# A change to a kernel

A Trainium2 kernel in raw Bass. Each change is traced through the code before it is run; then its result is given, and at the end why.

## The inputs

From the reference program:

~~~python
D_MODEL = 1024
BATCH = 1
SEQ = 256
DEPTH = 1
N_MIXERS = 3
N_LAYERS_A = len(range(0, DEPTH, N_MIXERS))
N_LAYERS_B = len(range(1, DEPTH, N_MIXERS))
N_LAYERS_C = len(range(2, DEPTH, N_MIXERS))
RMS_EPS = 1e-6
N_MOD = 6
FFN_HIDDEN = -(-8 * D_MODEL // (3 * 256)) * 256
NSA_HEAD_DIM = 64
NSA_HEADS = D_MODEL // NSA_HEAD_DIM
NSA_KV_GROUPS = 4
NSA_HEADS_PER_GROUP = NSA_HEADS // NSA_KV_GROUPS
CMP_LEN = 32
CMP_STRIDE = 16
CMP_HIDDEN = 2 * NSA_HEAD_DIM
SEL_LEN = 64
SEL_TOPK = 16
WINDOW = 512
NSA_Q_BLOCK = SEL_LEN
NSA_SCALE = NSA_HEAD_DIM ** -0.5
SEL_BIG = 1e9
NSA_IN = NSA_HEADS * NSA_HEAD_DIM + 6 * NSA_KV_GROUPS * NSA_HEAD_DIM + 3 * NSA_HEADS
RWKV_HEAD_DIM = 64
RWKV_HEADS = D_MODEL // RWKV_HEAD_DIM
DECAY_LORA = 64
AAA_LORA = 64
GATE_LORA = 128
RWKV_GN_EPS = 64e-5
POOL_WINDOWS = (2, 4, 8, 16)
POOL_GROUPS = len(POOL_WINDOWS)
POOL_GROUP_DIM = D_MODEL // POOL_GROUPS
kernel_name = "hybrid_nsa_rwkv7_pool_adaln_trunk"
~~~

The reference program's inputs, by name, type and shape:

~~~text
x: float32 [1, 256, 1024]
c: float32 [1, 1024]
ada_w: float32 [1, 1024, 6144]
ada_b: float32 [1, 6144]
norm_mix_w: float32 [1, 1024]
norm_ffn_w: float32 [1, 1024]
ffn_w_gate: float32 [1, 1024, 2816]
ffn_w_up: float32 [1, 1024, 2816]
ffn_w_down: float32 [1, 2816, 1024]
nsa_w_in: float32 [1, 1024, 2608]
nsa_cmp_pos: float32 [1, 2, 32, 64]
nsa_cmp_w1: float32 [1, 2, 2048, 128]
nsa_cmp_w2: float32 [1, 2, 128, 64]
nsa_qk_norm: float32 [1, 4, 64]
nsa_w_out: float32 [1, 1024, 1024]
rwkv_mu: float32 [0, 6, 1024]
rwkv_w_rkv: float32 [0, 3, 1024, 1024]
rwkv_w0: float32 [0, 1024]
rwkv_wd_a: float32 [0, 1024, 64]
rwkv_wd_b: float32 [0, 64, 1024]
rwkv_a0: float32 [0, 1024]
rwkv_wa_a: float32 [0, 1024, 64]
rwkv_wa_b: float32 [0, 64, 1024]
rwkv_wg_a: float32 [0, 1024, 128]
rwkv_wg_b: float32 [0, 128, 1024]
rwkv_k_k: float32 [0, 1024]
rwkv_k_a: float32 [0, 1024]
rwkv_r_k: float32 [0, 16, 64]
rwkv_ln_w: float32 [0, 1024]
rwkv_ln_b: float32 [0, 1024]
rwkv_w_out: float32 [0, 1024, 1024]
pool_w: float32 [0, 4, 256, 256]
pool_b: float32 [0, 1024]
pool_scale: float32 [0, 1024]
~~~

## The kernel

This version passes the check below. Parts that the changes do not touch are left out, as marked.

~~~python
from contextlib import ExitStack
import concourse.bass as bass
from concourse import mybir
F32 = mybir.dt.float32
F32R = mybir.dt.float32r
ALU = mybir.AluOpType
ACT = mybir.ActivationFunctionType
AX_X = mybir.AxisListType.X
P = 128
MASKED = 1e30
HUGE = 3e38
EPS = 1e-6
# ... lines 13 to 19 left out
def trunk_kernel(nc, x, c, ada_w, ada_b, norm_mix_w, norm_ffn_w, w_gate, w_up, w_down,
                 w_in, cmp_pos, cmp_w1, cmp_w2, qk_norm, w_out, out):
    _, SEQ, D = x.shape
    F = w_gate.shape[2]
    DK = qk_norm.shape[2]
    H = w_out.shape[1] // DK
    G = (w_in.shape[2] - H * DK - 3 * H) // (6 * DK)
    HG = H // G
    L = cmp_pos.shape[2]
    STRIDE = L // 2
    NC = (SEQ - L) // STRIDE + 1
    TT = SEQ // P
    KD = D // P
    NP = G // 2
    QD, KV = H * DK, G * DK
    NB = D // 512
    NJ = F // 256
    SCALE = float(DK) ** -0.5
    assert TT == 2 and KD == 8 and NP == 2 and DK == 64 and HG == 4 and L == 32 and F == NJ * 256
    HALF = 1024
    NRAW, NRING = 3, 6
    START = {"c": 0, "s": 4, "w": 8, "gates": 12, "q0": 14, "q1": 18, "out": 22}
    FFN0 = START["out"] + KD
    COLUMN = {"q0": 0, "q1": NP * HG * DK, "c": QD, "s": QD + 2 * KV, "w": QD + 4 * KV, "gates": QD + 6 * KV}
    NAT = {("s", 0): 0, ("s", 1): 1, ("w", 0): 2, ("w", 1): 3, ("q0", 0): 4, ("q0", 1): 5, ("q1", 0): 6, ("q1", 1): 7}
    ROOT = {use: n for n, use in enumerate(
        ["x", ("s", 0), ("s", 1), ("w", 0), ("w", 1), "kc", ("q0", 0), ("q0", 1), ("q1", 0), ("q1", 1),
# ... lines 47 to 53 left out
    def slot_of(j, what):
        if isinstance(j, int):
            return half_at(j, what) % NRING
        return (FFN0 + 5 + BLOCK.index(what)) % NRING
# ... lines 58 to 71 stand in the diff
        if m == Q1_STEP:
            order += [("q", 1, 0), ("q", 1, 1)]
        if m == NS // 2:
            order += [("cs", 1, 0), ("cs", 1, 1)]
# ... lines 76 to 81 left out
    T_AT = {use: n for n, use in enumerate(order)}
    with ExitStack() as ctx:
        def sem(name):
            return ctx.enter_context(nc.semaphore(name))
# ... lines 86 to 92 left out
        def at(name, shape, offset, dt=F32):
            return nc.alloc_sbuf_tensor_at(name, shape, dt, offset=offset)
        def sb(name, shape, dt=F32):
            offset = here[0]
            here[0] += sized(shape)
            return at(name, shape, offset, dt)
        def region(nbytes):
            offset = here[0]
            here[0] += nbytes
            return offset
# ... lines 103 to 114 left out
        c_rep = sb("c_rep", [P, KD, 32])
        rows = sb("rows", [P, 2, 512])
        ada_bias = sb("ada_bias", [P, 512])
        sums = sb("sums", [P, 12, 8])
# ... lines 119 to 121 left out
        qk_col = sb("qk_col", [P, 4])
# ... lines 123 to 129 left out
        qk_nat = sb("qk_nat", [4, 2, DK])
        pos_nat = sb("pos_nat", [2 * STRIDE, 2, DK])
        gel = sb("gel", [P, 2, 60])
        gel_t = sb("gel_t", [P, 2, 60])
        kcT = sb("kcT", [P, G * NC])
        kc_nat = sb("kc_nat", [G * NC, 2, DK])
        vc = sb("vc", [NC, G, DK])
        cmask = sb("cmask", [P, TT * HG, NC])
        cbias = sb("cbias", [P, NP, 2, TT * HG, NC])
        cprob = sb("cprob", [P, NP, 2 * TT * HG, NC])
        cstat = sb("cstat", [P, 4, 2 * TT * HG])
        cdist = sb("cdist", [P, TT, NC])
        kT = sb("kT", [P, NP, 2, SEQ])
        v_nat = sb("v_nat", [P, TT, 2, KV])
        r_q = region(4096)
        q_nat = at("q_nat", [P, TT, 512], r_q)
        gates_t = at("gates_t", [3 * H, SEQ], r_q)
        gm_b = at("gm_b", [P, D], r_q)
        r_qT = region(8192)
        qT = at("qT", [P, NP, TT, HG, P], r_qT)
        r_bias = region(16384)
        bias = at("bias", [P, H, 2 * P], r_bias)
        gf_b = at("gf_b", [P, D], r_bias)
        r_o = region(16384)
        o_hi = at("o_hi", [P, TT, KD, P], r_o, F32R)
        o_lo = at("o_lo", [P, TT, KD, P], r_o + 8192, F32R)
        sq = at("sq", [P, 512], r_o)
# ... lines 157 to 164 stand in the diff
        h_f = at("h_f", [P, KD, SEQ], r_p + 8192)
        NLATE = (4, 3)
        ada_l = [[at(f"ada_late{g}_{i}", [P, 4, 256], (r_p, r_h)[g] + 4096 * i) for i in range(NLATE[g])] for g in range(2)]
        r_pt = region(24576)
# ... lines 169 to 174 stand in the diff
        act_hi = at("act_hi", [P, 2, 256], r_pt + 6144, F32R)
        act_lo = at("act_lo", [P, 2, 256], r_pt + 8192, F32R)
        mixed = at("mixed", [P, 2, 512], r_pt + 10240)
        assert here[0] <= nc.sbuf_usable_end, here[0]
        bank = [ctx.enter_context(nc.psum_tensor(f"bank{i}", [P, 512], F32)) for i in range(8)]
# ... lines 180 to 186 stand in the diff
        consts = sem("consts")
        bias_ready = sem("bias_ready")
        dve = sem("dve")
        own = sem("own")
        pool = sem("pool")
        c_tanh, c_ready, sq_x = sem("c_tanh"), sem("c_ready"), sem("sq_x")
        params_t, cols_ready = sem("params_t"), sem("cols_ready")
        x2_ready, x2_squared, xn2_act = sem("x2_ready"), sem("x2_squared"), sem("xn2_act")
        var_ready, root_ready = sem("var_ready"), sem("root_ready")
        xn_ready, xnT, gates_done = sem("xn_ready"), sem("xnT"), sem("gates_done")
        ada_used, rows_ready, mix_cols = sem("ada_used"), sem("rows_ready"), sem("mix_cols")
        hf_ready, hhi_ready, h_ready = sem("hf_ready"), sem("hhi_ready"), sem("h_ready")
        copied, squared, scaled = sem("copied"), sem("squared"), sem("scaled")
        gates_ready = sem("gates_ready")
        t_filled, t_drained = sem("t_filled"), sem("t_drained")
        gel_sq, gel_in, gel_tanh, gel_ready, kc_sum, kc_ready = (sem(n) for n in ("gel_sq", "gel_in", "gel_tanh", "gel_ready", "kc_sum", "kc_ready"))
        s_ready, max_ready, exp_ready, weight_ready, p_ready = (sem(n) for n in ("s_ready", "max_ready", "exp_ready", "weight_ready", "p_ready"))
        cs_ready, ce_ready, cp_ready = sem("cs_ready"), sem("ce_ready"), sem("cp_ready")
        pv_done, ohi_ready, o_ready = sem("pv_done"), sem("ohi_ready"), sem("o_ready")
        late_used = sem("late_used")
        y_done = sem("y_done")
        xn2_ready, xn2T, h2f_ready, h2hi_ready, h2_ready = (sem(n) for n in ("xn2_ready", "xn2T", "h2f_ready", "h2hi_ready", "h2_ready"))
        th_ready, act_ready, ahi_ready, a_ready = (sem(n) for n in ("th_ready", "act_ready", "ahi_ready", "a_ready"))
        y2_done, out_ready, out_done = sem("y2_done"), sem("out_ready"), sem("out_done")
        def unit_of(n):
            return n // 2
        def raw_half(n, width=HALF):
            return raw[:, unit_of(n) % NRAW, (n % 2) * width:(n % 2 + 1) * width]
        def raw_ffn(what):
            slot = (START["out"] + KD) // 2 % NRAW + "GUD".index(what[0])
# ... lines 217 to 227 left out
        def width_of(n):
            return KD // 2 * 3 * H if START["gates"] <= n < START["q0"] else HALF
        block = ctx.enter_context(nc.Block())
        @block.sync
        def _(sp):
            for t in range(TT):
                sp.dma_start(x_sb[:, t, :], x[0, t * P:(t + 1) * P, :]).then_inc(x_in[t], 16)
            ada_v = ada_w[0].rearrange("(p k) n -> p k n", k=KD)
            def load(u, src, cols_of=2 * HALF, shape=None):
                dst = raw[:, u % NRAW, 0:cols_of]
                if shape:
                    dst = dst.rearrange("p (k n) -> p k n", n=shape)
                sp.dma_start(dst, src).then_inc(raw_in[u % NRAW], 16)
            def free(u):
# ... lines 242 to 250 stand in the diff
                free(u)
                if name == "gates":
                    load(u, w_in_v[:, :, COLUMN[name]:COLUMN[name] + 3 * H], KD * 3 * H, 3 * H)
                else:
                    load(u, w_in_v[:, 4 * part:4 * part + 4, COLUMN[name]:COLUMN[name] + 512], shape=512)
            def load_out(part):
# ... lines 257 to 260 left out
                for a in range(2):
                    sp.dma_start(raw[64 * a:64 * a + 64, u % NRAW, :].rearrange("p (i n) -> p i n", i=2),
                                 v[pr, a, :, i:i + 2, :]).then_inc(raw_in[u % NRAW], 8 * 2)
            def load_late(q):
                g, h, k = q // 16, q // 8 % 2, q % 8
                n, slot = q % 16, q % 16 % NLATE[g]
                if n >= NLATE[g]:
                    sp.wait_ge(late_used, q - NLATE[g] + 1)
                elif g == 0:
                    sp.wait_ge(h_ready, 4)
                else:
                    sp.wait_ge(used, START["out"])
                src = ada_v[:, k, 2048 * (g + 1):2048 * (g + 2)].rearrange("p (j n) -> p j n", j=4)[:, :, 256 * h:256 * h + 256]
                sp.dma_start(ada_l[g][slot][:], src).then_inc(late_in[g][slot], 16)
            for part in range(2):
# ... lines 276 to 281 stand in the diff
            for q in range(2):
                load_late(q)
            load_in("s", 1)
            for q in range(2, 5):
# ... lines 286 to 300 left out
            for part in range(2):
                load_in("q1", part)
            for part in range(3):
                load_out(part)
            def load_ffn(j, what):
                if isinstance(j, int) and j == 0:
                    free(FFN0 // 2 + "GUD".index(what))
                else:
                    last = {"G": (j - 1, "G1"), "U": (j - 1, "U1"), "D": (j, "D1")}[what]
                    if isinstance(j, int) and j == 1 and what != "D":
                        sp.wait_ge(lo_done, half_at(0, last[1]) + 1)
                    else:
                        jj, w = last
                        sp.wait_ge(lo_done, FFN0 + 5 + 6 * (jj - 1) + BLOCK.index(w) + 1)
# ... lines 315 to 322 left out
                sp.dma_start(dst, src).then_inc(raw_in[slot], 16)
# ... lines 324 to 335 left out
            for tt in range(TT):
                for nb in range(NB):
                    sp.wait_ge(out_ready, tt * NB + nb + 1)
                    sp.dma_start(out[0, tt * P:(tt + 1) * P, nb * 512:nb * 512 + 512],
                                 out_sb[:, tt, nb * 512:nb * 512 + 512]).then_inc(out_done, 16)
            sp.wait_ge(out_done, 16 * TT * NB)
        @block.gpsimd
        def _(gp):
            g = nc.gpsimd
            n_pool = [0]
            def link(ins):
                n_pool[0] += 1
                ins.then_inc(pool, 1)
                gp.wait_ge(pool, n_pool[0])
# ... lines 350 to 354 left out
            def root(use, n, parts=P):
                k = ROOT[use]
                gp.wait_ge(var_ready, k + 1)
                g.tensor_tensor(roots[0:parts, k, 0:n], sums[0:parts, k, 0:n], minus_half[0:parts, 0:n], ALU.pow).then_inc(root_ready, 1)
# ... lines 359 to 367 left out
            link(g.memset(cmask[:], 1.0))
            g.affine_select(out=cmask[:].rearrange("p (t i) n -> p t i n", t=TT), in_=cmask[:].rearrange("p (t i) n -> p t i n", t=TT),
                            compare_op=ALU.is_ge, fill=0.0, base=1 - L, pattern=[[P, TT], [0, HG], [-STRIDE, NC]], channel_multiplier=1)
            for pr in range(NP):
                v = cbias[:, pr].rearrange("p a (t i) n -> p a t i n", t=TT)
                for a in range(2):
                    last = g.affine_select(out=v[:, a], in_=v[:, a], compare_op=ALU.is_ge, fill=MASKED, base=1 - L,
                                           pattern=[[P, TT], [0, HG], [-STRIDE, NC]], channel_multiplier=1)
            link(last)
            gp.wait_ge(ada_used, KD)
            link(g.iota(bias[:, H - 1, :], pattern=[[-1, 2 * P]], base=P, channel_multiplier=1,
                        allow_small_or_imprecise_dtypes=True))
            for h in range(H):
                last = g.tensor_scalar(bias[:, h, :], bias[:, H - 1, :], slope[h], 0.0, ALU.mult, ALU.add)
            link(last)
# ... lines 383 to 386 left out
            root(("s", 0), G)
            root(("s", 1), G)
            root(("w", 0), G)
            root(("w", 1), G)
            root("kc", 1, G * NC)
            root(("q0", 0), 2 * HG)
            root(("q0", 1), 2 * HG)
            def normalise(m):
                n = P * (STEPS[m][1] + 1)
                gp.wait_ge(weight_ready, m + 1)
                for ab in range(4):
                    last = g.tensor_scalar(prob[:, m % 4, ab, 0:n], prob[:, m % 4, ab, 0:n], weight[:, m % 4, ab:ab + 1], 1.0,
# ... lines 399 to 405 stand in the diff
            root(("x2", 0), 1)
            root(("x2", 1), 1)
        @block.scalar
        def _(act):
            s = nc.scalar
            act.dma_start(cols[:, C_IN, :], c[0].rearrange("(p k) -> p k", k=KD)).then_inc(c_in, 16)
# ... lines 412 to 428 left out
            def hi(n):
                w = width_of(n)
                act.wait_ge(raw_in[unit_of(n) % NRAW], raw_target(n))
                if n >= NRING:
                    act.wait_ge(used, n - NRING + 1)
                s.activation(w_hi[:, n % NRING, 0:w], raw_half(n, w), ACT.Copy).then_inc(hi_done, 1)
# ... lines 435 to 442 left out
                act.wait_ge(used, n - NRING + 1)
                r = slot_of(j, what)
                s.activation(split_parts(w_hi, r, what), raw_ffn(what), ACT.Copy).then_inc(hi_done, 1)
            def ffn_target(slot, o):
                before = 16 * sum(2 if START["out"] // 2 <= v < FFN0 // 2 else 1 for v in range(slot, FFN0 // 2, NRAW))
                return before + 16 * (o + 1)
            DONE = {name: START[name] + (2 if name == "gates" else 4) for name in START}
            PREV = dict(zip(list(NAT)[1:], list(NAT)))
            def square(name, tt, bk, width):
                act.wait_ge(used, DONE[name])
                if NAT[name, tt] >= 1:
                    act.wait_ge(var_ready, ROOT[PREV[name, tt]] + 1)
                s.activation(sq[:, 0:width], bank[bk][:, 0:width], ACT.Square).then_inc(squared, 1)
# ... lines 456 to 461 stand in the diff
                    act.wait_ge(xnT, i + 1)
                    for k in (2 * i, 2 * i + 1):
                        last = s.activation(h_f[:, k, :], bank[i][:, (k % 2) * 256:(k % 2) * 256 + 256], ACT.Identity,
                                            scale=cols[:, SC_MIX, k:k + 1], bias=cols[:, SH_MIX, k:k + 1])
                    n_own[0] += 1
                    last.then_inc(own, 1)
                    act.wait_ge(own, n_own[0])
# ... lines 469 to 477 stand in the diff
            act.wait_ge(rows_ready, 1)
            load_bias(1)
            act.wait_ge(used, DONE["c"])
            for tt in range(TT):
                s.activation(kcv[:, tt], spread(bank[4 + 2 * tt][:, :].rearrange("p (g d) -> p g d", d=DK), 2, 2), ACT.Copy).then_inc(copied, 1)
            for n in range(7, 12):
                hi(n)
            for tt in range(TT):
                keys("s", tt, tt, 0)
            for n in range(12, 15):
                hi(n)
            act.wait_ge(t_filled, T_AT["hid",] + 1)
            hid = bank[4 + T_AT["hid",] % 2][:, 0:128].rearrange("p (v n) -> p v n", v=2)[:, :, 0:G * NC]
            s.activation(gel_t[:], hid, ACT.Square).then_inc(gel_sq, 1)
            for n in range(15, 16):
                hi(n)
# ... lines 494 to 497 left out
            hi(16)
            act.wait_ge(used, DONE["gates"])
            s.activation(gates_t[:], bank[6][0:3 * H, 0:SEQ], ACT.Tanh, scale=0.5).then_inc(gates_done, 1)
            for n in range(17, 20):
                hi(n)
            act.wait_ge(t_filled, T_AT["cw2",] + 1)
            kcb = bank[4 + T_AT["cw2",] % 2]
            s.activation(kc_nat[:, 0, :], kcb[0:G * NC, 0:DK], ACT.Square, accum_out=sums[0:G * NC, ROOT["kc"], 1:2]).then_inc(kc_sum, 1)
            for n in range(20, 22):
                hi(n)
            for tt in range(TT):
                square("q0", tt, tt, 512)
            act.wait_ge(rows_ready, 2)
# ... lines 511 to 522 left out
                pr, tt = v // TT, v % TT
                act.wait_ge(pv_done, v + 1)
                s.activation(o_hi[:, tt, HG * pr:HG * pr + HG, :], bank[6][:, :].rearrange("p (i n) -> p i n", i=HG),
                             ACT.Copy).then_inc(ohi_ready, 1)
# ... lines 527 to 539 stand in the diff
                    o_part((m - LAG) // HG - 1)
            o_part(NP * TT - 1)
            for n in (28, 29):
                hi(n)
            for what in FIRST_BLOCK[0:3]:
                hi_ffn(0, what)
            for tt in range(TT):
# ... lines 547 to 549 left out
                for nb in range(NB):
                    act.wait_ge(x2_ready, tt * NB + nb + 1)
                    s.activation(xn[:, tt, nb * 512:nb * 512 + 512], x_sb[:, tt, nb * 512:nb * 512 + 512], ACT.Square,
                                 accum_out=sums[:, ROOT["x2", tt], 4 + nb:5 + nb]).then_inc(x2_squared, 1)
                act.wait_ge(root_ready, ROOT["x2", tt] + 1)
                s.activation(xn[:, tt, 512:1024], x_sb[:, tt, 512:1024], ACT.Copy, scale=roots[:, ROOT["x2", tt], 0:1]).then_inc(xn2_act, 1)
# ... lines 556 to 594 left out
        def _(ve):
            v = nc.vector
            n_dve = [0]
            def link(ins):
                n_dve[0] += 1
                ins.then_inc(dve, 1)
                ve.wait_ge(dve, n_dve[0])
            def mean_eps(use, n, size, parts=P):
                v.tensor_scalar(sums[0:parts, ROOT[use], 0:n], sums[0:parts, ROOT[use], 0:n], 1.0 / size, EPS,
                                ALU.mult, ALU.add).then_inc(var_ready, 1)
# ... lines 605 to 612 left out
            v.tensor_copy(c_rep[:], spread(cols[:, C_ACT, :], 2, 32)).then_inc(c_ready, 1)
            ve.wait_ge(root_ready, ROOT["x"] + 1)
            for t in range(TT):
                v.tensor_scalar(xn[:, t, :], x_sb[:, t, :], roots[:, ROOT["x"], t:t + 1], None, ALU.mult).then_inc(xn_ready, 1)
# ... lines 617 to 631 left out
            def rows_of(gr, bk):
                ve.wait_ge(ada_used, KD) if gr == 0 else ve.wait_ge(late_used, 16 * gr)
                ve.wait_ge(bias_in[gr], 64)
                v.tensor_tensor(rows[:, gr % 2, :], bank[bk][:, :], ada_bias[:], ALU.add).then_inc(rows_ready, 1)
# ... lines 636 to 642 left out
            v.scalar_tensor_tensor(out=as_rows(SC_MIX), in0=columns_in(pb, 2), scalar=1.0, in1=as_rows(W_MIX), op0=ALU.add, op1=ALU.mult).then_inc(cols_ready, 1)
# ... lines 644 to 663 left out
            def t_bank(*use):
                ve.wait_ge(t_filled, T_AT[use] + 1)
                return bank[4 + T_AT[use] % 2]
            def drained(*use, ins):
                ins.then_inc(t_drained, 1)
            def spread_blocks(tt, kv):
                b = t_bank("c", tt, kv)
                for a in range(2):
# ... lines 672 to 674 left out
                    src = b[64 * a:64 * a + 64, :].rearrange("p (g n l) -> p g l n", g=G, l=STRIDE)
                    dst = blocks[64 * a:64 * a + 64, kv].rearrange("p l (g n) -> p g l n", g=G)
                    for g in range(G):
                        last = v.tensor_tensor(dst[:, g, :, at_n:at_n + n], src[:, g, :, first:first + n],
                                               spread(pos_col[64 * a:64 * a + 64, kv, :], 2, n), ALU.add)
                drained("c", tt, kv, ins=last)
            def head_sums(name, tt, heads):
                k = NAT[name, tt]
                ve.wait_ge(squared, k + 1)
                link(v.tensor_reduce(sums[:, ROOT[name, tt], 0:heads], sq[:, 0:heads * DK].rearrange("p (h d) -> p h d", d=DK), AX_X, ALU.add))
                v.tensor_scalar(sums[:, ROOT[name, tt], 0:heads], sums[:, ROOT[name, tt], 0:heads], 1.0 / DK, EPS,
                                ALU.mult, ALU.add).then_inc(var_ready, 1)
            def head_scale(name, tt, dst, bk, heads):
                ve.wait_ge(root_ready, ROOT[name, tt] + 1)
                if name[0] != "q":
                    ve.wait_ge(copied, NAT[name, tt] + 3)
                r = roots[:, ROOT[name, tt], 0:heads]
                if name[0] == "q":
                    v.tensor_tensor(dst.rearrange("p (i a d) -> p a i d", a=2, d=DK), bank[bk][:, :].rearrange("p (a i d) -> p a i d", a=2, d=DK),
                                    spread(r.rearrange("p (a i) -> p a i", a=2), 3, DK), ALU.mult).then_inc(scaled, 1)
                else:
                    v.tensor_tensor(dst.rearrange("p (h d) -> p h d", d=DK), bank[bk][:, 0:heads * DK].rearrange("p (h d) -> p h d", d=DK),
                                    spread(r, 2, DK), ALU.mult).then_inc(scaled, 1)
            for n, (tt, kv) in zip((7, 8, 9, 10), ((0, 0), (0, 1), (1, 0), (1, 1))):
# ... lines 699 to 701 left out
            for tt in range(TT):
                head_sums("s", tt, G)
            lo(12)
            for tt in range(TT):
                head_scale("s", tt, k_nat[:, tt, 0, :], tt, G)
            for n in range(13, 15):
                lo(n)
            b = t_bank("hid")
            hid = b[:, 0:128].rearrange("p (v n) -> p v n", v=2)[:, :, 0:G * NC]
            ve.wait_ge(gel_sq, 1)
            link(v.tensor_scalar(gel_t[:], gel_t[:], GELU_A, 1.0, ALU.mult, ALU.add))
            v.tensor_tensor(gel_t[:], gel_t[:], hid, ALU.mult).then_inc(gel_in, 1)
            lo(15)
            ve.wait_ge(gel_tanh, 1)
            link(v.tensor_scalar(gel_t[:], gel_t[:], 0.5, 0.5, ALU.mult, ALU.add))
            v.tensor_tensor(gel[:], gel_t[:], hid, ALU.mult).then_inc(t_drained, 1)
            for tt in range(TT):
                head_sums("w", tt, G)
            lo(16)
            for tt in range(TT):
                head_scale("w", tt, k_nat[:, tt, 1, :], 2 + tt, G)
            b = t_bank("gates")
            v.tensor_scalar(gates[:], b[:, 0:TT * 3 * H].rearrange("p (t n) -> p t n", t=TT), 0.5, 0.5, ALU.mult, ALU.add).then_inc(t_drained, 1)
            for tt in range(TT):
                b = t_bank("k", tt)
                for br in range(2):
                    last = v.tensor_scalar(kT[:, :, br, tt * P:(tt + 1) * P], b[:, br * 256:br * 256 + 256].rearrange("p (r n) -> p r n", r=NP),
                                           qk_col[:, 2 + br:3 + br], None, ALU.mult)
                last.then_inc(t_drained, 1)
                lo(17 + tt)
            lo(19)
            b = t_bank("cw2")
            ve.wait_ge(kc_sum, 1)
            v.tensor_copy(vc[:], b[0:NC, DK:DK + G * DK].rearrange("p (g d) -> p g d", g=G))
            v.tensor_scalar(sums[0:G * NC, ROOT["kc"], 0:1], sums[0:G * NC, ROOT["kc"], 1:2], 1.0 / DK, EPS,
                            ALU.mult, ALU.add).then_inc(var_ready, 1)
            ve.wait_ge(root_ready, ROOT["kc"] + 1)
# ... lines 739 to 746 stand in the diff
                for tt in range(TT):
                    b = t_bank("q", pr, tt)
                    v.tensor_scalar(qT[:, pr, tt], b[:, :].rearrange("p (i n) -> p i n", i=HG), qk_col[:, 0:1], None, ALU.mult).then_inc(t_drained, 1)
# ... lines 750 to 755 stand in the diff
            ve.wait_ge(bias_ready, 1)
            def c_scores(pr):
                cp = cprob[:, pr]
                for a in range(2):
                    b = t_bank("cs", pr, a)
                    last = v.tensor_tensor(cp[:, a * TT * HG:(a + 1) * TT * HG, :], b[:, 0:TT * HG * NC].rearrange("p (t n) -> p t n", n=NC),
                                           cbias[:, pr, a], ALU.add)
                    last.then_inc(t_drained, 1)
                ve.wait_ge(t_drained, T_AT["cs", pr, 1] + 1)
                link(v.tensor_reduce(cstat[:, 0, :], cp, AX_X, ALU.min))
                v.tensor_tensor(cp, cp, spread(cstat[:, 0, :], 2, NC), ALU.subtract).then_inc(cs_ready, 1)
            def c_weights(pr):
                cp = cprob[:, pr]
                ve.wait_ge(ce_ready, pr + 1)
                for a in range(2):
                    last = v.tensor_tensor(cp[:, a * TT * HG:(a + 1) * TT * HG, :], cp[:, a * TT * HG:(a + 1) * TT * HG, :], cmask[:], ALU.mult)
                link(last)
                link(v.tensor_reduce(cstat[:, 1, :], cp, AX_X, ALU.add))
                link(v.tensor_scalar(cstat[:, 1, :], cstat[:, 1, :], 1e-30, None, ALU.max))
                link(v.reciprocal(cstat[:, 2, :], cstat[:, 1, :]))
                for a in range(2):
                    h0 = (2 * pr + a) * HG
                    last = v.tensor_tensor(cstat[:, 3, a * TT * HG:(a + 1) * TT * HG].rearrange("p (t i) -> p t i", t=TT),
                                           cstat[:, 2, a * TT * HG:(a + 1) * TT * HG].rearrange("p (t i) -> p t i", t=TT),
                                           gates[:, :, h0:h0 + HG], ALU.mult)
                link(last)
                v.tensor_tensor(cp, cp, spread(cstat[:, 3, :], 2, NC), ALU.mult).then_inc(cp_ready, 1)
            def maxima(m):
# ... lines 784 to 788 left out
                for a in range(2):
                    h = (2 * pr + a) * HG + i
                    for br in range(2):
                        v.tensor_tensor_reduce(prob[:, m % 4, 2 * a + br, 0:n], bank[2 * (m % 2) + a][:, br * n:(br + 1) * n],
                                               bias[:, h, 2 * P - n:2 * P], 1.0, HUGE, ALU.add, ALU.min,
                                               negmax[:, m % 4, 2 * a + br:2 * a + br + 1]).then_inc(max_ready, 1)
            def weights(m):
                pr, tt, i = STEPS[m]
                ve.wait_ge(exp_ready, 4 * m + 4)
                link(v.reciprocal(recip[:, m % 4, :], den[:, m % 4, :]))
                gt = gates[:, tt, H:3 * H].rearrange("p (b r a i) -> p r i a b", b=2, r=NP, a=2)[:, pr, i]
                v.tensor_tensor(weight[:, m % 4, :].rearrange("p (a b) -> p a b", a=2), recip[:, m % 4, :].rearrange("p (a b) -> p a b", a=2),
                                gt, ALU.mult).then_inc(weight_ready, 1)
            def take_p(m):
# ... lines 803 to 805 left out
                if tt == 0:
                    b = t_bank("p", m, 0)
                    v.tensor_copy(pt[0][:, :, :, 0, i * P:(i + 1) * P], b[:, :].rearrange("p (a b n) -> p a b n", a=2, b=2)).then_inc(t_drained, 1)
                else:
                    for a in range(2):
                        b = t_bank("p", m, a)
                        v.tensor_copy(pt[1][:, a, :, :, i * P:(i + 1) * P], b[:, :].rearrange("p (b k n) -> p b k n", b=2, k=2)).then_inc(t_drained, 1)
            def take_pc(pr, tt):
                if pr * TT + tt > 0:
                    ve.wait_ge(pv_done, pr * TT + tt)
                for a in range(2):
                    b = t_bank("pc", pr, tt, a)
                    v.tensor_copy(pcT[:, a, :], b[0:NC, :]).then_inc(t_drained, 1)
            def o_rest(n):
                pr, tt = n // TT, n % TT
                ve.wait_ge(ohi_ready, n + 1)
                v.tensor_tensor(o_lo[:, tt, HG * pr:HG * pr + HG, :], bank[6][:, :].rearrange("p (i n) -> p i n", i=HG),
                                o_hi[:, tt, HG * pr:HG * pr + HG, :].bitcast(F32), ALU.subtract).then_inc(o_ready, 1)
# ... lines 824 to 843 stand in the diff
                    lo(ahead[m])
                if m >= LAG:
                    pr, tt, i = STEPS[m - LAG]
                    take_p(m - LAG)
                    if i == HG - 1:
# ... lines 849 to 855 stand in the diff
                lo(n)
            for nb in range(NB):
                b = t_bank("gm", nb)
                v.tensor_copy(gm_b[:, nb * 512:nb * 512 + 512], b[:, :]).then_inc(t_drained, 1)
            v.tensor_copy(as_rows(SH_FFN), columns_in(t_bank("shf"), 2)).then_inc(t_drained, 1)
            v.scalar_tensor_tensor(out=as_rows(SC_FFN), in0=columns_in(t_bank("scf"), 0), scalar=1.0, in1=as_rows(W_FFN),
                                   op0=ALU.add, op1=ALU.mult).then_inc(t_drained, 1)
            for what in FIRST_BLOCK[0:3]:
                lo_ffn(0, what)
            for tt in range(TT):
# ... lines 866 to 869 left out
                for nb in range(NB):
                    link(v.tensor_tensor(mixed[:, nb, :], bank[tt * NB + nb][:, :], gm_b[:, nb * 512:nb * 512 + 512], ALU.mult))
                    v.tensor_tensor(x_sb[:, tt, nb * 512:nb * 512 + 512], x_sb[:, tt, nb * 512:nb * 512 + 512], mixed[:, nb, :],
                                    ALU.add).then_inc(x2_ready, 1)
                k = ROOT["x2", tt]
                ve.wait_ge(x2_squared, NB * (tt + 1))
                link(v.tensor_tensor(sums[:, k, 0:1], sums[:, k, 4:5], sums[:, k, 5:6], ALU.add))
                mean_eps(("x2", tt), 1, D)
                ve.wait_ge(root_ready, k + 1)
                v.tensor_scalar(xn[:, tt, 0:512], x_sb[:, tt, 0:512], roots[:, k, 0:1], None, ALU.mult).then_inc(xn2_ready, 1)
            for tt in range(TT):
                ts = slice(tt * P, (tt + 1) * P)
                ve.wait_ge(xn2T, 2 * tt + 1)
                for k in range(4):
                    last = v.tensor_scalar(h_f[:, k, ts], bank[4 + 2 * tt][:, k * P:(k + 1) * P],
                                           cols[:, SC_FFN, k:k + 1], cols[:, SH_FFN, k:k + 1], ALU.mult, ALU.add)
# ... lines 886 to 890 left out
            def dve_gate(j, f):
                ve.wait_ge(th_ready, 2 * j + f + 1)
                v.scalar_tensor_tensor(out=sg[:, f, :], in0=th[:, f, :], scalar=1.0, in1=bank[4 + f][:, 0:256],
                                       op0=ALU.add, op1=ALU.mult).then_inc(dve, 1)
                ve.wait_ge(dve, n_dve[0] + 2 * j + f + 1)
                v.scalar_tensor_tensor(out=act_f[:, f, :], in0=sg[:, f, :], scalar=0.5, in1=bank[4 + f][:, 256:512],
                                       op0=ALU.mult, op1=ALU.mult).then_inc(act_ready, 1)
# ... lines 898 to 921 left out
            for nb in range(NB):
                b = t_bank("gf", nb)
                v.tensor_copy(gf_b[:, nb * 512:nb * 512 + 512], b[:, :]).then_inc(t_drained, 1)
            ve.wait_ge(t_drained, T_AT["gf", NB - 1] + 1)
            for tt in range(TT):
                ve.wait_ge(y2_done, 1) if tt == 0 else ve.wait_ge(used, half_at(NJ, "D1") + 1)
                for nb in range(NB):
                    link(v.tensor_tensor(mixed[:, nb, :], bank[tt * NB + nb][:, :], gf_b[:, nb * 512:nb * 512 + 512], ALU.mult))
                    v.tensor_tensor(out_sb[:, tt, nb * 512:nb * 512 + 512], x_sb[:, tt, nb * 512:nb * 512 + 512], mixed[:, nb, :],
                                    ALU.add).then_inc(out_ready, 1)
        @block.tensor
        def _(pe):
# ... lines 934 to 947 left out
            for k in range(KD):
                if k == 4:
                    pe.wait_ge(xn_ready, TT)
                    for kk in range(KD):
                        for tt in range(TT):
                            last = t.transpose(bank[kk // 2][:, (kk % 2) * 256 + tt * P:(kk % 2) * 256 + (tt + 1) * P],
# ... lines 954 to 962 stand in the diff
                    last = t.transpose(b[:, q * P:(q + 1) * P], rows[:, gr % 2, q * P:(q + 1) * P], ident[:, :])
                return last
            pe.wait_ge(rows_ready, 1)
            turn_rows(bank[5], 0).then_inc(mix_cols, 1)
            def late(q):
# ... lines 968 to 970 left out
                for j in range(4):
                    last = t.matmul(bank[7][32 * j:32 * j + 32, 256 * h:256 * h + 256], c_rep[:, k, :], ada_l[g][slot][:, j, :],
                                    start=(k == 0), stop=(k == KD - 1))
                last.then_inc(late_used, 1)
            def project(name, bks, hh):
                n = START[name] + hh
                pe.wait_ge(lo_done, n + 1)
                if name == "c":
                    pe.wait_ge(h_ready, hh + 1)
                for kk in range(2):
                    k = 2 * hh + kk
                    w = slice(kk * 512, kk * 512 + 512)
                    for tt in range(TT):
                        last = mm3(bank[bks[tt]][:, :], h_hi[:, k, tt * P:(tt + 1) * P], h_lo[:, k, tt * P:(tt + 1) * P],
                                   w_hi[:, n % NRING, w], w_lo[:, n % NRING, w], k == 0, k == KD - 1)
                last.then_inc(used, 1)
                for q in LATE_BEHIND.get(n, ()):
                    late(q)
            def t_bank(*use):
                n = T_AT[use]
                if n >= 2:
                    pe.wait_ge(t_drained, n - 1)
                return bank[4 + n % 2]
# ... lines 994 to 999 left out
            def hidden(kv):
                if kv == 0:
                    t_bank("hid")
                    pe.wait_ge(cw1_in, 64)
                    pe.wait_ge(t_drained, T_AT["c", 1, 1] + 1)
# ... lines 1005 to 1021 left out
            for hh in range(4):
                project("w", (2, 3), hh)
                if hh in (1, 2):
                    hidden(hh - 1)
            pe.wait_ge(copied, 2)
            for hh in range(2):
                n = START["gates"] + hh
                pe.wait_ge(lo_done, n + 1)
                for kk in range(4):
                    k = 4 * hh + kk
                    w = slice(kk * 3 * H, (kk + 1) * 3 * H)
                    last = mm3(bank[6][0:3 * H, 0:SEQ], w_hi[:, n % NRING, w], w_lo[:, n % NRING, w], h_hi[:, k, :], h_lo[:, k, :],
                               k == 0, k == KD - 1)
# ... lines 1035 to 1037 left out
            for hh in range(4):
                project("q0", (0, 1), hh)
                if hh == 0:
                    pe.wait_ge(gates_done, 1)
                    b = t_bank("gates")
# ... lines 1043 to 1045 left out
                if hh in (1, 2):
                    turn_k(hh - 1)
                if hh == 2:
                    pe.wait_ge(t_drained, T_AT["hid",] + 1)
                    pe.wait_ge(cw2_in, 16)
                    b = t_bank("cw2")
                    t.matmul(b[0:G * NC, 0:DK], gel[:, 0, :], cw2[:, 0, :], start=True, stop=True)
# ... lines 1053 to 1065 stand in the diff
                    pe.wait_ge(scaled, 5 + 2 * pr + tt)
                    for i in range(HG):
                        last = t.transpose(b[:, i * P:(i + 1) * P], q_nat[:, tt, i * P:(i + 1) * P], ident[:, :])
                    last.then_inc(t_filled, 1)
            def c_scores(pr):
                for a in range(2):
                    b = t_bank("cs", pr, a)
                    pe.wait_ge(t_drained, T_AT["q", pr, 1] + 1)
                    for tt in range(TT):
                        for i in range(HG):
                            gc = (2 * pr + a) * NC
                            o = (tt * HG + i) * NC
                            last = t.matmul(b[:, o:o + NC], qT[64 * a:64 * a + 64, pr, tt, i, :], kcT[64 * a:64 * a + 64, gc:gc + NC],
# ... lines 1079 to 1089 left out
            def turn(m):
                pr, tt, i = STEPS[m]
                pe.wait_ge(p_ready, m + 1)
                for bk in range(tt + 1):
                    b = t_bank("p", m, bk)
# ... lines 1095 to 1105 left out
            def values(pr, tt):
# ... lines 1107 to 1111 left out
                pe.wait_ge(t_drained, T_AT["pc", pr, tt, 1] + 1)
# ... lines 1113 to 1121 left out
            def attention_out(ck, tiles):
# ... lines 1123 to 1125 left out
                for tt in tiles:
                    for nb in range(NB):
                        w = slice(nb * 512, nb * 512 + 512)
                        last = mm3(bank[tt * NB + nb][:, :], o_hi[:, tt, ck, :], o_lo[:, tt, ck, :], w_hi[:, n % NRING, w], w_lo[:, n % NRING, w],
                                   ck == 0, ck == KD - 1)
                if 1 in tiles:
                    last.then_inc(used, 1)
                elif ck == KD - 1:
# ... lines 1134 to 1136 left out
            for m in range(NS + LAG):
                if m == Q1_STEP:
# ... lines 1139 to 1145 left out
                    scores(m)
                if m == NS:
                    pe.wait_ge(max_ready, 4 * NS)
                if m >= NS:
# ... lines 1150 to 1156 stand in the diff
                if m >= LAG:
                    pr, tt, i = STEPS[m - LAG]
                    turn(m - LAG)
                    if i == HG - 1:
# ... lines 1161 to 1164 left out
            for nb in range(NB):
                b = t_bank("gm", nb)
                t.matmul(b[:, :], ones[32 * nb:32 * nb + 1, :], rows[32 * nb:32 * nb + 1, 1, :], start=True, stop=True).then_inc(t_filled, 1)
            turn_rows(t_bank("shf"), 1).then_inc(t_filled, 1)
            pe.wait_ge(rows_ready, 3)
            turn_rows(t_bank("scf"), 0).then_inc(t_filled, 1)
            for tt in range(TT):
                for ck in range(HG, KD):
                    attention_out(ck, [tt])
            for i in range(4):
                tt, half = i // 2, i % 2
                pe.wait_ge(xn2_act if half else xn2_ready, tt + 1)
                if i == 0:
                    pe.wait_ge(t_drained, T_AT["scf",] + 1)
# ... lines 1179 to 1181 left out
            def gate_up(j, what):
# ... lines 1183 to 1185 left out
                col = 0 if what[0] == "G" else 256
# ... lines 1187 to 1239 left out
~~~

## The check

Each version is built for the chip and then run in the instruction-level simulator with its race detector on. The run must end, and the outputs must be finite and agree with the reference within bounds. A version can fail by a data race, a semaphore race, a deadlock, NaN or inf, wrong values, a read of memory that it has not written, or a refusal by the build. The simulator fills memory that was never written with NaN and refuses most reads of bytes that still belong to an earlier tile. The race detector takes semaphore waits and drains, with what follows from them, as order. Queue order serves between TensorE's matmuls and transposes, except in the row-tile case below; on another engine it does not order a compute instruction's write after an earlier compute instruction's read, whatever the distance. It also counts as data races, when nothing orders them, two engines on one PSUM bank and 32-partition quadrant, reads included; two matmuls from different row tiles of one tiling mode into one bank and quadrant; and two Pool instructions in which different Q7 cores both read or both write the same 16 partitions, the cores being counted from each operand's start partition. A wait on an engine's compute instruction covers its earlier compute instructions. Most reads of SBUF or PSUM bytes last written under another tensor's name are refused, padding included.

## Change 1, to the kernel above

~~~diff
--- before.py
+++ after.py
@@ -58,14 +58,14 @@
     STEPS = [(pr, tt, i) for pr in range(NP) for tt in range(TT) for i in range(HG)]
     NS = len(STEPS)
     LAG = 3
-    Q1_STEP = 6
+    Q1_STEP = 7
     Q1_AT = {0: 2, 1: 3}
     LATE_BEHIND = {}
     for n, q in zip(range(START["s"], START["gates"]), ((0,), (1, 2), (3,), (4, 5), (6,), (7, 8), (9,), (10,))):
         LATE_BEHIND[n] = q
     for n, q in zip(range(START["q0"], START["q1"]), ((11, 12), (13,), (14,), (15,))):
         LATE_BEHIND[n] = q
-    LATE_STEP = {m: (16 + 2 * (m - 5), 17 + 2 * (m - 5)) for m in range(5, 13)}
+    LATE_STEP = {m: range(16 + 2 * (m - 7), 18 + 2 * (m - 7)) for m in range(7, 15)}
     order = [("c", tt, kv) for tt in range(TT) for kv in range(2)]
     order += [("hid",), ("gates",), ("k", 0), ("k", 1), ("cw2",), ("kc",), ("q", 0, 0), ("q", 0, 1), ("cs", 0, 0), ("cs", 0, 1)]
     for m in range(NS + LAG):
@@ -157,8 +157,6 @@
         kcv = at("kcv", [P, TT, 2 * G, 2, DK], r_o + 8192)
         k_nat = at("k_nat", [P, TT, 2, KV], r_o + 2048)
         out_sb = at("out_sb", [P, TT, D], r_o + 8192)
-        ada_e = [at("ada_e0", [P, 4, 512], r_bias), at("ada_e1", [P, 4, 512], r_bias + 8192),
-                 at("ada_e2", [P, 4, 512], r_o)]
         r_p = region(16384)
         prob = at("prob", [P, 4, 4, 2 * P], r_p)
         xn = at("xn", [P, TT, D], r_p)
@@ -169,6 +167,8 @@
         cw1 = at("cw1", [P, 2, STRIDE, P], r_pt)
         blocks = at("blocks", [P, 2, STRIDE, G * NC], r_pt + 16384)
         pt = [at("pt0", [P, 2, 2, 1, HG * P], r_pt + 16384), at("pt1", [P, 2, 2, 2, HG * P], r_pt)]
+        ada_e = [at(f"ada_e{k}", [P, 4, 512], offset) for k, offset in enumerate(
+            [r_bias, r_bias + 8192, r_o, r_o + 8192, r_qT, r_pt, r_pt + 8192, r_pt + 16384])]
         th = at("th", [P, 2, 256], r_pt)
         sg = at("sg", [P, 2, 256], r_pt + 2048)
         act_f = at("act_f", [P, 2, 256], r_pt + 4096)
@@ -180,7 +180,7 @@
         x_in = [sem(f"x_in{t}") for t in range(TT)]
         c_in, norm_in, qk_in, pos_in, cw2_in, cw1_in = (sem(n) for n in ("c_in", "norm_in", "qk_in", "pos_in", "cw2_in", "cw1_in"))
         bias_in = [sem(f"bias_in{g}") for g in range(3)]
-        ada_in = [sem(f"ada_in{i}") for i in range(3)]
+        ada_in = [sem(f"ada_in{k}") for k in range(KD)]
         late_in = [[sem(f"late_in{g}_{i}") for i in range(NLATE[g])] for g in range(2)]
         raw_in = [sem(f"raw_in{i}") for i in range(NRAW)]
         hi_done, lo_done, used = sem("hi_done"), sem("lo_done"), sem("used")
@@ -242,9 +242,7 @@
                 if u >= NRAW:
                     sp.wait_ge(lo_done, 2 * (u - NRAW) + 2)
             for k in range(KD):
-                if k >= 3:
-                    sp.wait_ge(ada_used, k - 2)
-                sp.dma_start(ada_e[k % 3][:], ada_v[:, k, 0:2048].rearrange("p (j n) -> p j n", j=4)).then_inc(ada_in[k % 3], 16)
+                sp.dma_start(ada_e[k][:], ada_v[:, k, 0:2048].rearrange("p (j n) -> p j n", j=4)).then_inc(ada_in[k], 16)
             w_in_v = w_in[0].rearrange("(k p) n -> p k n", p=P)
             def load_in(name, part):
                 u = START[name] // 2 + part
@@ -276,6 +274,7 @@
                 load_in("c", part)
             load_in("s", 0)
             w1_v = cmp_w1[0].rearrange("v (a l d) f -> v a d l f", a=2, l=STRIDE)
+            sp.wait_ge(ada_used, KD)
             for kv in range(2):
                 for a in range(2):
                     sp.dma_start(cw1[64 * a:64 * a + 64, kv, :, :], w1_v[kv, a]).then_inc(cw1_in, 16)
@@ -399,7 +398,7 @@
                                            ALU.mult, ALU.mult)
                 last.then_inc(p_ready, 1)
             for m in range(NS):
-                if m == 4:
+                if m == 5:
                     root(("q1", 0), 2 * HG)
                     root(("q1", 1), 2 * HG)
                 normalise(m)
@@ -456,6 +455,7 @@
             def keys(name, tt, bk, br):
                 square(name, tt, bk, KV)
                 s.activation(v_nat[:, tt, br, :], bank[bk][:, KV:2 * KV], ACT.Copy).then_inc(copied, 1)
+            hi(0)
             for i in range(4):
                 if i % 2:
                     act.wait_ge(cols_ready, 1)
@@ -469,9 +469,7 @@
                 else:
                     act.wait_ge(hf_ready, i // 2 + 1)
                 s.activation(h_hi[:, 2 * i:2 * i + 2, :], h_f[:, 2 * i:2 * i + 2, :], ACT.Copy).then_inc(hhi_ready, 1)
-                if i == 0:
-                    hi(0)
-                if i == 2:
+                if i == 1:
                     hi(1)
             for n in range(2, 7):
                 hi(n)
@@ -527,13 +525,13 @@
             c_exp(0)
             ahead = {0: 22, 1: 23, 2: 24, 4: 25, 5: 26, 6: 27}
             for m in range(NS + LAG):
-                if m == 4:
-                    for tt in range(TT):
-                        square("q1", tt, 6 + tt, 512)
                 if m == NS // 2:
                     c_exp(1)
                 if m < NS:
                     exps(m)
+                if m == 4:
+                    for tt in range(TT):
+                        square("q1", tt, 6 + tt, 512)
                 if m in ahead:
                     hi(ahead[m])
                 if m > LAG and (m - LAG) % HG == 0:
@@ -739,8 +737,6 @@
             for a in range(2):
                 last = v.tensor_scalar(kc_nat[:, a, :], b[0:G * NC, 0:DK], roots[0:G * NC, ROOT["kc"], 0:1], None, ALU.mult)
             last.then_inc(t_drained, 1)
-            b = t_bank("kc")
-            v.tensor_scalar(kcT[:], b[:, 0:G * NC], qk_col[:, 1:2], None, ALU.mult).then_inc(t_drained, 1)
             lo(20)
             rows_of(1, 7)
             def queries(pr):
@@ -750,6 +746,8 @@
             for tt in range(TT):
                 head_sums("q0", tt, 2 * HG)
             lo(21)
+            b = t_bank("kc")
+            v.tensor_scalar(kcT[:], b[:, 0:G * NC], qk_col[:, 1:2], None, ALU.mult).then_inc(t_drained, 1)
             for tt in range(TT):
                 head_scale("q0", tt, q_nat[:, tt, :], tt, 2 * HG)
             queries(0)
@@ -824,20 +822,20 @@
             c_scores(0)
             ahead = {0: 22, 1: 23, 2: 24, 4: 25, 5: 26, 6: 27}
             for m in range(NS + LAG):
-                if m == 5:
-                    for tt in range(TT):
-                        head_scale("q1", tt, q_nat[:, tt, :], 6 + tt, 2 * HG)
                 if m == Q1_STEP:
                     queries(1)
                 if m == NS // 2:
                     c_scores(1)
                 if m < NS:
                     maxima(m)
+                if m == Q1_STEP - 1:
+                    for tt in range(TT):
+                        head_scale("q1", tt, q_nat[:, tt, :], 6 + tt, 2 * HG)
                 if m in (0, NS // 2):
                     c_weights(0 if m == 0 else 1)
                 if 1 <= m <= NS:
                     weights(m - 1)
-                if m == 4:
+                if m == 5:
                     for tt in range(TT):
                         head_sums("q1", tt, 2 * HG)
                 if m in ahead:
@@ -849,7 +847,7 @@
                         take_pc(pr, tt)
                 if m > LAG and (m - LAG) % HG == 0:
                     o_rest((m - LAG) // HG - 1)
-                if m == 14:
+                if m == 15:
                     rows_of(2, 7)
             o_rest(NP * TT - 1)
             for n in (28, 29):
@@ -954,9 +952,9 @@
                                                xn[:, tt, kk * P:(kk + 1) * P], ident[:, :])
                         if kk % 2:
                             last.then_inc(xnT, 1)
-                pe.wait_ge(ada_in[k % 3], 16 * (k // 3 + 1))
+                pe.wait_ge(ada_in[k], 16)
                 for j in range(4):
-                    last = t.matmul(bank[4][32 * j:32 * j + 32, :], c_rep[:, k, :], ada_e[k % 3][:, j, :], start=(k == 0), stop=(k == KD - 1))
+                    last = t.matmul(bank[4][32 * j:32 * j + 32, :], c_rep[:, k, :], ada_e[k][:, j, :], start=(k == 0), stop=(k == KD - 1))
                 last.then_inc(ada_used, 1)
             def turn_rows(b, gr):
                 for q in range(4):
@@ -1053,13 +1051,13 @@
                     for g in range(G):
                         last = t.matmul(b[0:NC, DK + g * DK:DK + (g + 1) * DK], gel[:, 1, g * NC:(g + 1) * NC], cw2[:, 1, :], start=True, stop=True)
                     last.then_inc(t_filled, 1)
-                if hh == 3:
+            pe.wait_ge(rows_ready, 2)
+            for hh in range(2):
+                project("q1", (6, 7), hh)
+                if hh == 0:
                     pe.wait_ge(t_drained, T_AT["cw2",] + 1)
                     b = t_bank("kc")
                     t.transpose(b[:, 0:G * NC], kc_nat[:].rearrange("p a d -> p (a d)"), ident[0:G * NC, 0:G * NC]).then_inc(t_filled, 1)
-            pe.wait_ge(rows_ready, 2)
-            for hh in range(2):
-                project("q1", (6, 7), hh)
             def queries(pr):
                 for tt in range(TT):
                     b = t_bank("q", pr, tt)
@@ -1150,7 +1148,7 @@
                     attention_out(m - NS, range(TT))
                 if m in Q1_AT:
                     project("q1", (6, 7), Q1_AT[m])
-                if m == 5:
+                if m == Q1_STEP:
                     pe.wait_ge(scaled, 8)
                 for q in LATE_STEP.get(m, ()):
                     late(q)
~~~

### Trace

1. The hunks, in the diff's order.
- `Q1_STEP` goes 6 to 7, and `LATE_STEP` moves from m=5..12 to m=7..14. These touch `order`/`T_AT` and bank 7.
- `ada_e` becomes eight tiles over `r_bias`, `r_o`, `r_qT` and `r_pt`.
- `ada_in` becomes eight semaphores.
- SP drops its per-tile `ada_used` wait and adds one `ada_used, KD` wait before the `cw1` loads.
- Pool runs the q1 roots at m=5 instead of m=4.
- ACT issues `hi(0)` before the i loop and `hi(1)` at i=1.
- ACT places the q1 squares after `exps(4)` instead of before it.
- DVE takes `kcT` after `lo(21)`.
- DVE places `head_scale("q1")` at m=6 after `maxima`, and `head_sums("q1")` at m=5. `rows_of(2,7)` goes to m=15.
- PE indexes `ada_e[k]`, turns `kc` after the first q1 projection, and waits `scaled, 8` at m=7.

2. The `ada_e` space. Each tile is 4·512·4 = 8192 bytes. `r_bias` (16384) holds e0 and e1, `r_o` (16384) holds e2 and e3, `r_qT` (8192) holds e4, and `r_pt` (24576) holds e5, e6 and e7. All fit, and no region grows.

3. Could a later tenant write before the matmuls have read?
- `cw1` (e5, e6) is loaded after `sp.wait_ge(ada_used, KD)`.
- `kcv` (e3) is written by ACT after `used, DONE["c"]`, which PE raises after the ada matmuls.
- `blocks` (e7) is written by DVE after `t_filled` from PE transposes of the c projection.
- `qT` (e4) is written after `t_bank("q", ...)`.
- `bias` (e0, e1) keeps `gp.wait_ge(ada_used, KD)`.

A wait on an engine's compute instruction covers its earlier compute instructions, so these close. Where the early x squares go is left out, so that is not judged.

4. Does SP's new wait block anything PE needs for `ada_used`? Before it SP has issued x, all eight ada loads and units 0, 1 and 2 of `raw`, and `free` waits only for u>=3. PE needs `ada_in[k]` at 16, `c_rep` and `xn_ready`, all fed without later SP work. One semaphore per DMA also fits the rule in the Trainium skill's DMA page that in-flight DMAs should not share one. Closed.

5. `hi(0)` and `hi(1)` read raw unit 0 and, with n < 6, have no `used` wait. The `hi_done` order stays 0, 1. ACT then goes on to the h copies, and nothing SP does for unit 0 waits on ACT. Closed.

6. The moved `kc` turn. PE turns `kc` after q1's half 0, whose gate is `lo_done` 19. DVE supplies `rows_ready` 2 and `lo(20)`, `lo(21)` before `t_bank("kc")`. `hi(20)` and `hi(21)` wait `used` 15 and 16, which the q0 projections (ending at 18) exceed. The T order still has cw2, kc, q on both sides. Closed.

7. Banks 6 and 7 under the later q1 work. Could PE overwrite bank 6 at m=6, now that the `scaled, 8` wait is at m=7? At m=6, `STEPS[3]` = (0,0,3), so the attention values of (0,0) are due, and bank 6 is where ACT reads them (`bank[6]` in `o_part`). PE has `pe.wait_ge(t_drained, T_AT["pc", pr, tt, 1] + 1)` in `values`. DVE raises that in `take_pc` at m=6, after `head_scale("q1")` at m=6 in DVE order. So matmuls behind that wait are ordered. The late matmuls into bank 7 start at m=7 behind `scaled, 8`. q=31 falls at m=14, before `rows_of(2,7)` at m=15. Closed as far as printed.

8. The q1 chain across ACT, DVE and Pool. ACT at m=4 now runs `exps(4)`, then
`square("q1", tt, 6 + tt, 512)` for tt=0 and 1, then `hi(ahead[m])`, which is `hi(25)`. Inside `square`:
`act.wait_ge(var_ready, ROOT[PREV[name, tt]] + 1)`.
For ("q1",0), `PREV` is ("q0",1), whose ROOT is 7, so the wait is for 8, which q0's `head_sums` gave. For ("q1",1), `PREV` is ("q1",0), whose ROOT is 8 (x 0, s 1-2, w 3-4, kc 5, q0 6-7, q1 8-9), so the wait is for 9. The ninth increment is DVE's `head_sums("q1", 0)`. This wait guards the single `sq` buffer.

9. When does DVE issue that `head_sums`? It is now under `if m == 5:`. The DVE body runs `maxima`, `weights(m-1)`, `head_sums` if m is 5, then `if m in ahead: lo(ahead[m])`. At m=4, `ahead[4]` is 25, so DVE meets `lo(25)` one trip before `head_sums("q1", 0)`. Before the change `head_sums` stood at m=4 ahead of that same `lo(25)`, and ACT's second square was released first.

10. What does `lo(25)` need? Its body is left out. It forms the remainder of the slot that `hi(25)` fills, and ACT's `w_hi` write is signalled by `hi_done` alone. A correct `lo(25)` must therefore wait on a later compute instruction of ACT or, more likely, have 26 on `hi_done`. The `hi(25)` that gives it stands on ACT after both squares. So:
- ACT, m=4: `square("q1",1)` waits for `var_ready` 9, which DVE gives at m=5.
- DVE, m=4: `lo(25)` waits for `hi_done` 26, which ACT gives after `square("q1",1)`.

Can another increment break the ring? `var_ready` is raised once per ROOT entry in order, as `root` waiting for k+1 shows, and the next ones (x2) come after the loop. `hi_done` is raised only by ACT, in order. Neither can.

11. Do both engines reach those points? `exps(4)` precedes the squares, so `weights(4)` is not the obstacle. `square("q1",0)` needs `used` 22, and PE projects halves 2 and 3 at m=2 and m=3 with `hi(20)` and `hi(21)` already made. DVE needs only `maxima(4)` and `weights(3)`. No printed line stops either engine sooner.

12. Moving Pool's roots to m=5 is consistent by itself: `normalise(4)` needs `weight_ready` 5 from DVE's m=5, then the root needs that trip's `head_sums`. Pool adds no way out of the ring.

13. Weighing. The enlarged `ada_e` and the moved bank-6 and bank-7 waits close on printed lines. The ring between ACT's second q1 square and DVE's `lo(25)` holds on every schedule, because both streams are in program order. The one unseen link is the `hi_done` wait in `lo`, which the data dependence requires. The forecast is a deadlock at step m=4.

Verdict before the run: it deadlocks (chance of passing: 4 in 100).

### Result

The version deadlocked.

~~~text
DeadlockException: Deadlock detected!
simulate(): machine quiescent with 28 timeline(s) still parked — deadlock:
  core 0 I-1402: parked on SemWait { wait: SyncWait { sync_type: semaphore, id: 129, ant_name: Some("hi_done"), wait_mode: sem_ge_imm, wait_value: Some(26), wait_reg: None }, receive_overhead_ns: 7 }
  core 0 I-213: parked on SemWait { wait: SyncWait { sync_type: semaphore, id: 179, ant_name: Some("late_used"), wait_mode: sem_ge_imm, wait_value: Some(17), wait_reg: None }, receive_overhead_ns: 0 }
  core 0 I-2580: parked on SemWait { wait: SyncWait { sync_type: semaphore, id: 161, ant_name: Some("t_drained"), wait_mode: sem_ge_imm, wait_value: Some(16), wait_reg: None }, receive_overhead_ns: 29 }
  core 0 I-445: parked on SemWait { wait: SyncWait { sync_type: semaphore, id: 171, ant_name: Some("weight_ready"), wait_mode: sem_ge_imm, wait_value: Some(5), wait_reg: None }, receive_overhead_ns: 35 }
[cut]
~~~

## Trying a fix

Steps 8 to 10 found it: I-1402, `hi_done` at 26, is DVE's `lo(25)` at m=4. `weight_ready` 5 is Pool's `normalise(4)`, downstream; the message is cut. ACT's squares must share a trip with `head_sums`: m=5, where Pool's roots already stand, keeping the delay.

~~~diff
--- before.py
+++ after.py
@@ -530,5 +530,5 @@
                 if m < NS:
                     exps(m)
-                if m == 4:
+                if m == 5:
                     for tt in range(TT):
                         square("q1", tt, 6 + tt, 512)
~~~

`hi(25)` now precedes both squares. At m=5 DVE's `head_sums` stands before `lo(26)`, so it releases the second square before `hi(26)` is needed; `exps(5)` needs only the earlier `maxima(5)`. Pool's roots follow `normalise(4)` and serve `head_scale` at m=6. Banks 6 and 7 stay guarded by `take_pc` and `scaled` 8. The remaining risk is a hidden fault in the later late-row schedule or in unprinted waits. Chance of passing: 87 in 100.

The patched version passed the check.

The pass confirms that with both q1 squares after `exps(5)`, in the trip of DVE's `head_sums` and Pool's roots, the cycle is gone and no second fault shows; it was not run on a chip. It is a cure, giving up the change's place for the squares after `exps(4)`. Putting `hi(25)` ahead of them would also do, by the code, so that the squares "must share a trip" with `head_sums` was too strict. That `exps(5)` "needs only the earlier `maxima(5)`" guesses at left-out lines.

## Why change 1 failed

The deciding rule comes from the code: when a wait in each of two in-order streams stands ahead of the increment that the other wait needs, neither is satisfied. Before the change, both squares and both sums belonged to trip m=4, ahead of that trip's `hi` and `lo`. A chip would hang too: the Trainium skill's page on debugging hangs lists unsatisfiable semaphore waits as a cause.

The trace in hindsight. The forecast was right, and steps 8 to 10 decided it. Recounted, step 11 has one false detail: it has PE project q1's halves 2 and 3 at m=2 and m=3, but `Q1_AT = {0: 2, 1: 3}` is keyed by trip, so `project("q1", (6, 7), Q1_AT[m])` does them at m=0 and m=1. Its conclusion stands, since `used` 22 then comes earlier still. Step 10 inferred the wait inside the left-out body of `lo`; the message bears it out. ACT's own wait, for `var_ready` 9, is not in the printed part of the message and rests on the code. Step 3 left the early x squares unjudged, and step 7 closed "as far as printed"; the failing run stopped too early to settle step 7, but the patched version passed with those lines unchanged.

To carry over. When one half of a handshake over a single buffer is moved to a later trip of a software-pipelined loop, list what each engine's stream holds between the old and new places, and check that none of it waits on work queued behind the other half.
